# A change to a kernel

A Trainium2 kernel in raw Bass. Each change is traced through the code before it is run; then its result is given, and at the end why.

## The inputs

From the reference program:

~~~python
D_MODEL = 1024
BATCH = 1
SEQ = 512
DEPTH = 1
MLA_HEADS = 8
MLA_NOPE_DIM = 64
MLA_ROPE_DIM = 32
MLA_V_DIM = 64
MLA_Q_RANK = 256
MLA_KV_RANK = 128
MOBA_HEADS = 8
MOBA_HEAD_DIM = 64
MOBA_BLOCK = 256
MOBA_TOPK = 3
MOBA_Q_CHUNK = 32
D_FF = 4 * D_MODEL
ROPE_THETA = 10000.0
NORM_EPS = 1e-6
Q_BLOCK = 128
NEG_INF = -1e30
MLA_WIDTH = MLA_HEADS * MLA_V_DIM
MOBA_WIDTH = MOBA_HEADS * MOBA_HEAD_DIM
MIX_WIDTH = MLA_WIDTH + MOBA_WIDTH
IN_COLS = MLA_Q_RANK + MLA_KV_RANK + MLA_ROPE_DIM + 3 * MOBA_WIDTH
kernel_name = 'hymba_mla_moba_sandwich_layer'
_drawn_inputs = setup_inputs
def setup_inputs(seed: int = 0) -> dict:
    key = jax.random.key(seed)
    ks = jax.random.split(key, 14)
    def nrm(k, shape, scale):
        return jax.random.normal(k, shape, jnp.float32) * scale
    def gain(k, n):
        return 1.0 + 0.05 * jax.random.normal(k, (DEPTH, n), jnp.float32)
    return {
        'x': nrm(ks[0], (BATCH, SEQ, D_MODEL), 1.0),
        'attn_pre_g': gain(ks[1], D_MODEL),
        'w_in': nrm(ks[2], (DEPTH, D_MODEL, IN_COLS), D_MODEL ** -0.5),
        'mla_q_norm_g': gain(ks[3], MLA_Q_RANK),
        'w_mla_q_up': nrm(ks[4], (DEPTH, MLA_Q_RANK, MLA_HEADS * (MLA_NOPE_DIM + MLA_ROPE_DIM)), MLA_Q_RANK ** -0.5),
        'mla_kv_norm_g': gain(ks[5], MLA_KV_RANK),
        'w_mla_kv_up': nrm(ks[6], (DEPTH, MLA_KV_RANK, MLA_HEADS * (MLA_NOPE_DIM + MLA_V_DIM)), MLA_KV_RANK ** -0.5),
        'w_out': nrm(ks[7], (DEPTH, MIX_WIDTH, D_MODEL), MIX_WIDTH ** -0.5),
        'attn_post_g': gain(ks[8], D_MODEL),
        'mlp_pre_g': gain(ks[9], D_MODEL),
        'w_up': nrm(ks[10], (DEPTH, D_MODEL, D_FF), D_MODEL ** -0.5),
        'w_down': nrm(ks[11], (DEPTH, D_FF, D_MODEL), D_FF ** -0.5),
        'mlp_post_g': gain(ks[12], D_MODEL),
    }
def setup_inputs(seed=0):
    import zlib
    import numpy as np
    out = dict(_drawn_inputs(seed))
    spreads = {}
    factors = {}
    for name, (base, spread) in spreads.items():
        noise = np.random.default_rng([zlib.crc32(name.encode()), seed]).standard_normal(out[name].shape)
        drawn = base * np.exp(spread * noise) if base else spread * noise
        out[name] = __import__('jax').numpy.asarray(drawn.astype(out[name].dtype))
    for name, factor in factors.items():
        out[name] = (out[name] * factor).astype(out[name].dtype)
    return out
~~~

## The kernel

This version passes the check below. Parts that the changes do not touch are left out, as marked.

~~~python
from contextlib import ExitStack
import concourse.bass as bass
from concourse import mybir
F32 = mybir.dt.float32
F32R = mybir.dt.float32r
BF16 = mybir.dt.bfloat16
ALU = mybir.AluOpType
ACT = mybir.ActivationFunctionType
P = 128
EPS = 1e-6
NEG = -1e30
NOPE, ROPE, VD = 64, 32, 64
HEADS = 8
MOBA_D = 64
TOP = 512
def build(nc, x, attn_pre_g, w_in, mla_q_norm_g, w_mla_q_up, mla_kv_norm_g, w_mla_kv_up, w_out,
          attn_post_g, mlp_pre_g, w_up, w_down, mlp_post_g, rope_table, x_cols, out):
    S, D = x.shape[1], x.shape[2]
    F = w_up.shape[2]
    QR, KVR = w_mla_q_up.shape[1], w_mla_kv_up.shape[1]
    NT = S // P
# ... lines 22 to 24 left out
    HW = HEADS * MOBA_D
    QH = NOPE + ROPE
    CW = 2048
    NH = 2 * HEADS
    SCALE = [float(QH) ** -0.5] * HEADS + [float(MOBA_D) ** -0.5] * HEADS
    assert (S, D, F, NT, CA) == (512, 1024, 4096, 4, 416)
# ... lines 31 to 42 left out
    OUT_CH = [10, 11, 12, 13]
    UP_CH = 14
    DOWN_CH = UP_CH + NF // 2
    NO = len(OUT_CH)
    def w_slot(r):
        return 1 - r % 2 if r > KV_CH else r % 2
    GROUP_COLS = [(0, CA), (CA, HW), (CA + HW, HW), (CA + 2 * HW, HW)]
    TRI = NT * (NT + 1) // 2 * P
    with ExitStack() as ctx:
        def sb(name, shape, dt=F32, stack=ctx):
            return stack.enter_context(nc.sbuf_tensor(name, shape, dt))
        def sem(name):
            return ctx.enter_context(nc.semaphore(name))
# ... lines 56 to 65 left out
        with ExitStack() as inputs:
            uT_hi = sb("uT_hi", [P, ND, S], F32R, stack=inputs)
            uT_lo = sb("uT_lo", [P, ND, S], F32R, stack=inputs)
# ... lines 69 to 73 left out
        raw = [sb(f"w_raw{i}", [P, CW]) for i in range(2)]
        w_hi = [sb(f"w_hi{i}", [P, CW], F32R) for i in range(2)]
        w_lo = [sb(f"w_lo{i}", [P, CW], F32R) for i in range(2)]
        att = ExitStack()
        with ExitStack() as mla:
            cT_hi = sb("cT_hi", [P, 3, S], F32R, stack=mla)
            cT_lo = sb("cT_lo", [P, 3, S], F32R, stack=mla)
            wkv_hi = sb("wkv_hi", [P, HEADS * P], F32R, stack=mla)
            wkv_lo = sb("wkv_lo", [P, HEADS * P], F32R, stack=mla)
            q_nat = sb("q_nat", [P, NT, HEADS * QH], stack=mla)
        wo_hi = [sb(f"wo_hi{i}", [P, CW], F32R, stack=att) for i in range(2)]
        wo_lo = [sb(f"wo_lo{i}", [P, CW], F32R, stack=att) for i in range(2)]
        mq_nat = sb("mq_nat", [P, NT, HW], stack=att)
        mk_nat = sb("mk_nat", [P, NT, HW], stack=att)
        with ExitStack() as start:
            x_sb = sb("x_sb", [P, NT, D], stack=start)
            junk_pre = sb("junk_pre", [P, D], BF16, stack=start)
        v_sb = sb("v_sb", [P, 2, NT, HW], stack=att)
        qT_hi = [sb(f"qT_hi{i}", [P, S], F32R, stack=att) for i in range(2)]
        qT_lo = [sb(f"qT_lo{i}", [P, S], F32R, stack=att) for i in range(2)]
        kT_hi = [sb(f"kT_hi{i}", [P, S], F32R, stack=att) for i in range(2)]
        kT_lo = [sb(f"kT_lo{i}", [P, S], F32R, stack=att) for i in range(2)]
        with ExitStack() as pre:
            lat_g = sb("lat_g", [P, QR + KVR], stack=pre)
            rope_sb = sb("rope_sb", [P, NT, rope_table.shape[1]], stack=pre)
            cn = sb("cn", [P, NT, QR + KVR], stack=pre)
            kr = sb("kr", [P, NT, ROPE], stack=pre)
            krr = sb("krr", [P, NT, ROPE], stack=pre)
            rt1 = sb("rt1", [P, 2, HW], stack=pre)
            rt2 = sb("rt2", [P, 2, HW], stack=pre)
        probs = [sb(f"probs{i}", [P, TRI], stack=att) for i in range(2)]
        pT = [sb(f"pT{i}", [P, TRI], stack=att) for i in range(4)]
# ... lines 106 to 113 stand in the diff
        relu = sb("relu", [P, 2, S])
        c11 = relu
        def u1(t):
            return u1_t[:, TOP * t:TOP * t + TOP]
# ... lines 118 to 124 left out
        with ExitStack() as norms:
            un = sb("un", [P, D], stack=norms)
            junk_post = sb("junk_post", [P, D], BF16, stack=norms)
        stage = [sb("stage0", [P, CW])]
        r_row = sb("r_row", [P, S])
# ... lines 130 to 132 left out
        ps = [ctx.enter_context(nc.psum_tensor(f"bank{b}", [P, TOP], F32)) for b in range(8)]
# ... lines 134 to 138 left out
        raw_in = [sem(f"raw{i}_in") for i in range(2)]
# ... lines 140 to 144 left out
        wo_ready = sem("wo_ready")
        w_used = sem("w_used")
# ... lines 147 to 159 left out
        cT_full, krT_full = sem("cT_full"), sem("krT_full")
        ch, cl = sem("ch"), sem("cl")
        krh, krl = sem("krh"), sem("krl")
        qup, qup_c, q_roped = sem("qup"), sem("qup_c"), sem("q_roped")
# ... lines 164 to 169 stand in the diff
        p5_ready = sem("p5_ready")
        o_full, oh, ol = sem("o_full"), sem("oh"), sem("ol")
        y_full = sem("y_full")
        y_s = sem("y_s")
# ... lines 174 to 188 left out
        NP = NH // 2
        FIRST = HEADS // 2
        def slot(i):
            return i % 2 if i < HEADS else (i // 2 + 1) % 3
# ... lines 193 to 198 stand in the diff
            return w[:, :].rearrange("p (k h c) -> p h k c", h=HEADS, k=2)
        def prepared(i):
            return i < NH and (i < HEADS or i % 2 == 0)
        def preps(i):
            return i + 1 if i < HEADS else HEADS + (i - HEADS) // 2 + 1
        def q_bank(i):
            return (0, 2, 3)[i] if i < 3 else 5 if i <= HEADS + 2 else 6
        def k_bank(i):
            return (1, 6)[i // 2] if i < 4 else 7 if i <= HEADS + 2 else 5
        def k_preps(i):
            return i // 2 + 1
        S_AT = [(0, 0), (1, 0), (0, P), (2, 0)]
        S_ORDER = [3, 1, 0, 2]
        PAIR_AT = [((2, 3 * P), (7, 3 * P)), ((0, 0), (1, 0)), ((2, 0), (7, 0)), ((0, 0), (1, 0))]
        PAIR_ORDER = [(3, 0), (3, 1), (2, 0), (0, 0), (2, 1), (0, 1), (1, 0), (1, 1)]
        PAIR_MAXES = (1, 2, 4, 4, 6, 6, 7, 8)
        PT_AT = [(3, 0), (4, 0), (5, 0), (4, 3 * P)]
# ... lines 216 to 227 stand in the diff
            return 3 * NT + (7, 10, 11, 12)[t]
        def y_rstd(t):
            return 3 * NT + t + 1 + max(t - 2, 0)
        N1, N2, N3 = NF // 4, NF // 2, NF // 8
# ... lines 232 to 246 left out
        def d_raw(c):
            return KEPT[c] if c in KEPT else (raw + raw_more)[c % 4]
# ... lines 249 to 256 left out
        def _(sp):
            def chunk(r, src, n):
                if r - 2 in OUT_CH:
                    sp.wait_ge(wo_ready, OUT_CH.index(r - 2) + 1)
                elif r >= 2:
                    sp.wait_ge(w_ready, r - 1)
                k = src.shape[1]
                dst = raw[r % 2][:, 0:n].rearrange("p (k n) -> p k n", k=k)
# ... lines 265 to 269 left out
            def first_rows(k):
                w = slice(CA * (k % 4), CA * (k % 4) + CA)
                sp.dma_start(raw[k // 4][:, w], w_in_v[:, k, 0:CA]).then_inc(raw_in[k // 4] if k % 4 == 3 else first_in[k], 16)
# ... lines 273 to 285 left out
            chunk(Q_CH, w_q_v, 2 * HEADS * QH)
# ... lines 287 to 289 left out
            for i, r in enumerate(OUT_CH):
                chunk(r, w_out_v[:, 2 * i:2 * i + 2, :], CW)
            sp.wait_ge(o_full, NH // 2)
# ... lines 293 to 302 left out
            def up_load(i, j):
                sp.wait_ge(w_ready, i * 2 + (UP_CH + j - 1 - NO))
                sp.dma_start(raw[j][:, :].rearrange("p (k n) -> p k n", k=ND),
# ... lines 306 to 311 left out
            def down_chunk(c):
                if c < 2:
                    sp.wait_ge(w_ready, DOWN_CH + c - 1 - NO)
                elif c == 3:
                    sp.wait_ge(up_full, NF)
                elif c > 3:
# ... lines 318 to 320 left out
                elif c < N1 + N2:
# ... lines 322 to 357 left out
        def _(pool):
# ... lines 359 to 397 left out
            def out_piece(n):
                per = CW // PIECE
                c, w = n // per, slice(PIECE * (n % per), PIECE * (n % per) + PIECE)
                s = w_slot(OUT_CH[c])
                hi, lo = (w_hi[s], w_lo[s]) if c < 2 else (wo_hi[c - 2], wo_lo[c - 2])
                pool.wait_ge(wo_hi_ready, n + 1)
                last = nc.gpsimd.tensor_tensor(lo[:, w], raw[c % 2][:, w], hi[:, w].bitcast(F32), ALU.subtract)
                if n % per == per - 1:
                    last.then_inc(wo_ready, 1)
            def norm(i, t):
                pr = probs[i % 4][:, p_off(t):p_off(t) + P * (t + 1)]
# ... lines 409 to 416 stand in the diff
            for m in range(FIRST, NP):
                for n, (i, tiles) in enumerate(((2 * m, (3,)), (2 * m + 1, (3,)), (2 * m, (1, 0, 2)), (2 * m + 1, (1, 0, 2)))):
                    pool.wait_ge(s_ri, 4 * m + n + 1)
                    for t in tiles:
# ... lines 421 to 428 stand in the diff
                    rms(4, t - 2, D, h_sq(t - 2))
            for t in range(NT - 2, NT):
                rms(4, t, D, h_sq(t))
# ... lines 432 to 440 left out
        def _(act):
# ... lines 442 to 444 left out
            SLOT_LEFT = {2: (w_used, 1), 3: (proj, NT), 4: (w_used, 2), 5: (proj, 2 * NT), 6: (w_used, 3),
                         8: (proj, 3 * NT), 9: (qup, 2 * NT), 10: (w_used, 4), 11: (proj, 4 * NT),
                         12: (kT_full, HEADS // 2), 13: (kT_full, HEADS // 2), 14: (w_used, 5), 15: (w_used, 6)}
# ... lines 448 to 451 left out
            def hi_part(out, whole, scale=1.0):
                return nc.scalar.activation(out, whole, ACT.Copy, scale=scale)
            def in_hi(i):
                r, n = IN_CH[i], GROUP_COLS[i // 2][1]
                arrived(r)
                for k in range(4):
                    w, kg = slice(n * k, n * k + n), 4 * (i % 2) + k
                    last = hi_part(w_hi[w_slot(r)][:, w], raw[r % 2][:, w], g_in[:, kg:kg + 1])
                last.then_inc(wh_ready, 1)
            def first_hi(k):
                act.wait_ge(x_cols_in[k], 16)
                hi_part(uT_hi[:, k, :], x_raw[:, k, :]).then_inc(uh, 1)
# ... lines 464 to 466 left out
                w = slice(CA * (k % 4), CA * (k % 4) + CA)
                hi_part(w_hi[w_slot(k // 4)][:, w], raw[k // 4][:, w], g_in[:, k:k + 1]).then_inc(in_rows(k, first_h, wh_ready)[0], 1)
# ... lines 469 to 476 left out
            def transposed_hi(t):
                for b in range(2):
                    act.wait_ge(uT_full, 2 * t + b + 1)
                    hi_part(uT_hi[:, 4 * b:4 * b + 4, P * t:P * t + P],
# ... lines 481 to 488 left out
            for t in range(NT):
# ... lines 490 to 494 left out
                hi_part(kr[:, t, :], ps[t][:, QR + KVR:CA], r).then_inc(kr_c, 1)
            in_hi(4)
            for j in range(3):
                act.wait_ge(cT_full, j + 1)
                hi_part(cT_hi[:, j, :], ps[j][:, :]).then_inc(ch, 1)
            act.wait_ge(krT_full, 1)
            for i in range(2):
                hi_part(kT_hi[i][NOPE:QH, :], ps[3][0:ROPE, :]).then_inc(krh, 1)
            in_hi(5)
            arrived(Q_CH)
            hi_part(w_hi[Q_CH % 2][:, 0:2 * HEADS * QH], raw[Q_CH % 2][:, 0:2 * HEADS * QH]).then_inc(wh_ready, 1)
            arrived(KV_CH)
            hi_part(by_kind(wkv_hi), by_head(raw[KV_CH % 2])).then_inc(wh_ready, 1)
            in_hi(6)
            for n in range(2 * NT):
                act.wait_ge(qup, n + 1)
                nc.scalar.copy(q_nat[:, n // 2, 4 * QH * (n % 2):4 * QH * (n % 2 + 1)],
                               ps[n][:, 0:4 * QH]).then_inc(qup_c, 1)
            for t in range(NT):
                act.wait_ge(v_full, t + 1)
# ... lines 515 to 533 stand in the diff
                                     bias=nb[:, i % 4, t:t + 1], scale=-1.0,
                                     accum_out=rs[:, i % 4, t:t + 1]).then_inc(s_exp, 1)
            def exps(i, tiles):
                if i >= 4:
                    act.wait_ge(pT_full, 3 * (i - 3))
                for t in tiles:
# ... lines 540 to 542 left out
            def pair_exps(m, which):
                for n in which:
                    t, h = PAIR_ORDER[n]
                    if t == 3:
                        act.wait_ge(pT_full, 3 * (2 * m + h - 3))
                    act.wait_ge(s_nb, 2 * NT * m + PAIR_MAXES[n])
                    exp_tile(2 * m + h, t, *PAIR_AT[t][h])
            def p_part(i, n):
                if ACT_COPIES(i, n):
                    if n == 0 and i >= 4:
                        act.wait_ge(o_full, (i - 4) // 2 + 1)
                    b, to, w = PT_COPY[n]
                    act.wait_ge(pT_full, 3 * i + n + 1)
                    nc.scalar.copy(pT[i % 4][:, to:to + w], ps[b][:, 0:w]).then_inc((p3_ready, None, p5_ready)[n], 1)
            def o_part(m):
                act.wait_ge(o_full, m + 1)
                hi_part(uT_hi[:, m, :], ps[6][:, :]).then_inc(oh, 1)
            def out_piece(n):
                per = CW // PIECE
                c, w = n // per, slice(PIECE * (n % per), PIECE * (n % per) + PIECE)
                if n % per == 0:
                    arrived(OUT_CH[c])
                hi = w_hi[w_slot(OUT_CH[c])] if c < 2 else wo_hi[c - 2]
                hi_part(hi[:, w], raw[OUT_CH[c] % 2][:, w]).then_inc(wo_hi_ready, 1)
# ... lines 567 to 570 left out
            for t in range(NT):
# ... lines 572 to 577 left out
                hi_part(v_sb[:, 1, t, :], ps[4 + t][:, :], stat[:, 0, t, 3:4]).then_inc(v_ready, 1)
            p_part(0, 0)
            p_part(0, 2)
            for i in range(1, HEADS - 1):
                if i >= 2:
                    p_part(i - 1, 0)
                if i <= 4:
# ... lines 585 to 592 stand in the diff
                if i == 6:
                    k_part(HEADS + 2)
                q_part(i + 2)
                exps(i + 1, S_ORDER[1:])
                if i in (4, 5):
                    k_part(i + 3)
            for m in range(FIRST, NP):
                a, b = 2 * m - 2, 2 * m - 1
                if m == FIRST:
                    o_part(1)
                pair_exps(m, [0])
                if m == FIRST:
                    q_part(HEADS + 2)
                elif m <= FIRST + 2:
                    p_part(a - 1, 2)
                pair_exps(m, [1])
# ... lines 609 to 628 stand in the diff
                out_piece(n)
            def mlp_hi(j, r):
                act.wait_ge(raw_in[j], (r - j) * 8 + 16)
                for k in range(ND):
                    w = slice(256 * k, 256 * k + 256)
                    last = hi_part(w_hi[1 - j][:, w], raw[j][:, w], g_up[:, k:k + 1])
# ... lines 635 to 652 left out
            def down_w_hi(c):
# ... lines 654 to 658 left out
                elif c >= 2:
                    act.wait_ge(d_used, c - 1)
                for w in (slice(0, CW // 2), slice(CW // 2, CW)):
                    hi_part(w_hi[1 - c % 2][:, w], d_raw(c)[:, w]).then_inc(dwh, 1)
            def down_a_hi(c):
# ... lines 664 to 666 left out
                if c < N1:
                    act.wait_ge(a_ready, 4 * c + 4)
                    last = hi_part(a[:, :, :].rearrange("p (c m) n -> p c m n", m=2), a5[:, 2 * c:2 * c + 2, :, 0, :])
                elif c < N1 + N2:
                    q = c - N1
                    act.wait_ge(s1_ready, q // 2 + 1)
                    hi_part(a[:, 0:2, :], a5[:, q, 0, :, :])
                    hi_part(a[:, 2, :], a5[:, q, 1, 1, :])
                    last = hi_part(a[:, 3, :], s2[:, q, :])
                else:
                    q = c - N1 - N2
                    act.wait_ge(s4_ready, 2 * q + 2)
                    last = hi_part(a[:, :, :], a5[:, 4 * q:4 * q + 4, 1, 0, :])
# ... lines 680 to 724 left out
        def _(dve):
# ... lines 726 to 730 left out
            def lo_part(out, whole, hi):
                return nc.vector.tensor_tensor(out, whole, hi.bitcast(F32), ALU.subtract)
            def lo_scaled(out, whole, scale, hi):
                return nc.vector.scalar_tensor_tensor(out=out, in0=whole, scalar=scale, in1=hi.bitcast(F32),
                                                      op0=ALU.mult, op1=ALU.subtract)
            def in_lo(i):
                r, n = IN_CH[i], GROUP_COLS[i // 2][1]
                dve.wait_ge(wh_ready, r + 1)
                for k in range(4):
                    w, kg = slice(n * k, n * k + n), 4 * (i % 2) + k
                    last = lo_scaled(w_lo[w_slot(r)][:, w], raw[r % 2][:, w], g_in[:, kg:kg + 1], w_hi[w_slot(r)][:, w])
                last.then_inc(w_ready, 1)
            def first_lo(k):
                dve.wait_ge(*in_rows(k, first_h, wh_ready))
                w, s = slice(CA * (k % 4), CA * (k % 4) + CA), w_slot(k // 4)
                lo_scaled(w_lo[s][:, w], raw[k // 4][:, w], g_in[:, k:k + 1], w_hi[s][:, w]).then_inc(in_rows(k, first_ready, w_ready)[0], 1)
                dve.wait_ge(uh, k + 1)
                lo_part(uT_lo[:, k, :], x_raw[:, k, :], uT_hi[:, k, :]).then_inc(ul, 1)
            def transposed_lo(n0, t):
                for b in range(2):
                    dve.wait_ge(uh, n0 + 2 * t + b + 1)
                    sl = (slice(None), slice(4 * b, 4 * b + 4), slice(P * t, P * t + P))
                    lo_part(uT_lo[sl], ps[2 * t + b][:, :].rearrange("p (k n) -> p k n", k=4), uT_hi[sl]).then_inc(ul, 1)
# ... lines 754 to 797 left out
            for j in range(3):
                dve.wait_ge(ch, j + 1)
                lo_part(cT_lo[:, j, :], ps[j][:, :], cT_hi[:, j, :]).then_inc(cl, 1)
            dve.wait_ge(krh, 2)
            for i in range(2):
                lo_part(kT_lo[i][NOPE:QH, :], ps[3][0:ROPE, :], kT_hi[i][NOPE:QH, :]).then_inc(krl, 1)
            in_lo(5)
            dve.wait_ge(wh_ready, Q_CH + 1)
            w = slice(0, 2 * HEADS * QH)
            lo_part(w_lo[Q_CH % 2][:, w], raw[Q_CH % 2][:, w], w_hi[Q_CH % 2][:, w]).then_inc(w_ready, 1)
            dve.wait_ge(wh_ready, KV_CH + 1)
            lo_part(by_kind(wkv_lo), by_head(raw[KV_CH % 2]), by_kind(wkv_hi)).then_inc(w_ready, 1)
# ... lines 810 to 813 left out
            for t in range(NT):
                dve.wait_ge(qup_c, 2 * t + 2)
                q4 = q_nat[:, t, :].rearrange("p (h c) -> p h c", c=QH)[:, :, NOPE:QH].rearrange("p h (s d) -> p h s d", s=2)
# ... lines 817 to 832 left out
            def maxes(i, tiles):
                for t in tiles:
                    dve.wait_ge(s_full, 3 * i + min(S_ORDER.index(t) + 1, 3))
                    row_max(i, t, *S_AT[t])
            def pair_maxes(m, which):
                for n in which:
                    t, h = PAIR_ORDER[n]
                    dve.wait_ge(s_full, 6 * m + {3: 1, 2: 3, 0: 3, 1: 5}[t] + h)
                    row_max(2 * m + h, t, *PAIR_AT[t][h])
            def inverse_sums(i):
                for n, w in enumerate((slice(3, 4), slice(0, 3))):
                    dve.wait_ge(s_exp, NT * i + (1, NT)[n])
                    nc.vector.reciprocal(rs[:, i % 4, w], rs[:, i % 4, w]).then_inc(s_ri, 1)
            def pair_sums(m, n):
                dve.wait_ge(s_exp, 2 * NT * m + (1, 2, 7, 8)[n])
                w = slice(3, 4) if n < 2 else slice(0, 3)
# ... lines 849 to 865 stand in the diff
                        dve.wait_ge(o_full, (i - 4) // 2 + 1)
                    b, to, w = PT_COPY[n]
                    dve.wait_ge(pT_full, 3 * i + n + 1)
                    nc.vector.tensor_copy(pT[i % 4][:, to:to + w], ps[b][:, 0:w]).then_inc((None, p4_ready, p5_ready)[n], 1)
            def o_part(m):
                dve.wait_ge(oh, m + 1)
                lo_part(uT_lo[:, m, :], ps[6][:, :], uT_hi[:, m, :]).then_inc(ol, 1)
# ... lines 873 to 883 left out
            inverse_sums(1)
            p_part(0, 1)
            def out_piece(n):
# ... lines 887 to 893 stand in the diff
                if i >= 2:
                    inverse_sums(i)
                    p_part(i - 1, 1)
# ... lines 897 to 908 left out
            for m in range(FIRST, NP):
                a, b = 2 * m - 2, 2 * m - 1
                if m == FIRST:
                    o_part(1)
                pair_maxes(m, [0, 1, 2, 3])
                if m == FIRST:
                    q_part(HEADS + 2)
                p_part(a, 1)
                pair_sums(m, 0)
# ... lines 918 to 923 stand in the diff
                pair_sums(m, 3)
                if m < FIRST + 2:
                    k_part(2 * m + 4)
                    q_part(2 * m + 4)
# ... lines 928 to 936 stand in the diff
            def mlp_lo(j, r):
                dve.wait_ge(wh_ready, r + (1 - NO))
                for k in range(ND):
                    w = slice(256 * k, 256 * k + 256)
                    last = lo_scaled(w_lo[1 - j][:, w], raw[j][:, w], g_up[:, k:k + 1], w_hi[1 - j][:, w])
# ... lines 942 to 945 left out
            def scaled(norm, t, y, n_sq, n_rstd, n_g):
                dve.wait_ge(g_post_in, n_g)
                for b in range(2):
                    w = slice(TOP * b, TOP * b + TOP)
# ... lines 950 to 955 left out
                for b in range(2):
                    w = slice(TOP * b, TOP * b + TOP)
# ... lines 958 to 966 left out
            def down_w_lo(c):
                for n, w in enumerate((slice(0, CW // 2), slice(CW // 2, CW))):
                    dve.wait_ge(dwh, 2 * c + n + 1)
                    last = lo_part(w_lo[1 - c % 2][:, w], d_raw(c)[:, w], w_hi[1 - c % 2][:, w])
                last.then_inc(dwl, 1)
            def down_a_lo(c):
                hi, lo, a5 = a_hi[c % 3], a_lo[c % 3], pairs_of(act_sb)
                dve.wait_ge(ah, c + 1)
                if c < N1:
                    last = lo_part(lo[:, :, :].rearrange("p (c m) n -> p c m n", m=2), a5[:, 2 * c:2 * c + 2, :, 0, :],
                                   hi[:, :, :].rearrange("p (c m) n -> p c m n", m=2))
                elif c < N1 + N2:
                    q = c - N1
                    lo_part(lo[:, 0:2, :], a5[:, q, 0, :, :], hi[:, 0:2, :])
                    lo_part(lo[:, 2, :], a5[:, q, 1, 1, :], hi[:, 2, :])
                    last = lo_part(lo[:, 3, :], s2[:, q, :], hi[:, 3, :])
                else:
                    q = c - N1 - N2
                    last = lo_part(lo[:, :, :], a5[:, 4 * q:4 * q + 4, 1, 0, :], hi[:, :, :])
# ... lines 986 to 1006 left out
            def block_sums(i, j, kept=False):
# ... lines 1008 to 1012 left out
                for m, (total, a, b) in enumerate(((b11, b12, b11), (b12, b22, b12), (b22, b22, b11), (b21, b21, b22))):
# ... lines 1014 to 1016 left out
            def token_sum(n, which):
                a5, two = pairs_of(act_sb), slice(2 * n, 2 * n + 2)
# ... lines 1019 to 1052 left out
            def scaled_y(t, n):
                for b in range(2):
                    w = slice(TOP * b, TOP * b + TOP)
# ... lines 1056 to 1059 left out
            def residual(t, n, halves, ready):
                dve.wait_ge(rstd, 5 * NT + n + 1)
                for b in range(2):
                    w = slice(TOP * b, TOP * b + TOP)
# ... lines 1064 to 1117 left out
        def _(pe):
# ... lines 1119 to 1128 left out
            def first_group():
                for k in range(ND):
                    s, w = w_slot(k // 4), slice(CA * (k % 4), CA * (k % 4) + CA)
                    passes = ((uT_hi, w_hi), (uT_hi, w_lo), (uT_lo, w_hi))
# ... lines 1133 to 1148 left out
                    if k == 3:
                        last.then_inc(w_used, 1)
            def group(g, before_tile):
                n = GROUP_COLS[g][1]
                for part in range(2):
                    r = IN_CH[2 * g + part]
                    for t in range(NT):
# ... lines 1156 to 1158 left out
                        tok = slice(P * t, P * t + P)
                        for k in range(4):
                            w = slice(n * k, n * k + n)
                            last = mm3(ps[4 + t][:, 0:n], uT_hi[:, 4 * part + k, tok], uT_lo[:, 4 * part + k, tok],
                                       w_hi[w_slot(r)][:, w], w_lo[w_slot(r)][:, w], part == 0 and k == 0, part == 1 and k == 3)
                        if part == 1:
                            last.then_inc(proj, 1)
                    if part == 0:
                        last.then_inc(w_used, 1)
# ... lines 1168 to 1187 left out
            for n in range(2 * NT):
# ... lines 1189 to 1191 left out
                for k in range(2):
                    w = slice(HEADS * QH * k + 4 * QH * hf, HEADS * QH * k + 4 * QH * (hf + 1))
                    last = mm3(ps[n][:, 0:4 * QH], cT_hi[:, k, P * t:P * t + P], cT_lo[:, k, P * t:P * t + P],
                               w_hi[Q_CH % 2][:, w], w_lo[Q_CH % 2][:, w], k == 0, k == 1)
                last.then_inc(qup, 1)
            pe.wait_ge(w_ready, KV_CH + 1)
            wv_hi, wv_lo = wkv_hi[:, HEADS * NOPE:], wkv_lo[:, HEADS * NOPE:]
# ... lines 1199 to 1202 left out
                last.then_inc(v_full, 1)
            def q_prep(i):
                if prepared(i):
                    if i == 0:
# ... lines 1207 to 1213 stand in the diff
                        pe.wait_ge(p5_ready, i - 2)
                    if i == HEADS:
                        pe.wait_ge(roped, 2 * NT)
                    b, rows = q_bank(i), QH if i < HEADS else P
                    src, c0 = (q_nat, QH * i) if i < HEADS else (mq_nat, MOBA_D * (i - HEADS))
                    for t in range(NT):
                        last = nc.tensor.transpose(ps[b][0:rows, P * t:P * t + P], src[:, t, c0:c0 + rows], ident[:, :])
                    last.then_inc(qT_full, 1)
            def k_prep(i):
                if i % 2 == 0 and i < NH:
                    b = k_bank(i)
                    if i in (2, 4):
# ... lines 1226 to 1233 stand in the diff
                    else:
                        c0 = MOBA_D * (i - HEADS)
                        for t in range(NT):
                            last = nc.tensor.transpose(ps[b][:, P * t:P * t + P], mk_nat[:, t, c0:c0 + P], ident[:, :])
                    last.then_inc(kT_full, 1)
            def scores(i, tiles=range(NT)):
                if 0 in tiles:
                    pe.wait_ge(kl, 2 if i == 0 else preps(i))
                    pe.wait_ge(ql, preps(i))
                s, r = slot(i), slice(0, QH)
                for n in tiles:
# ... lines 1245 to 1247 left out
                        pe.wait_ge(s_exp, NT * (i - 1) + (n + 1 if n < 2 else NT))
                    w, tok = P * (t + 1), slice(P * t, P * t + P)
                    last = mm3(ps[b][:, c:c + w], qT_hi[s][r, tok], qT_lo[s][r, tok], kT_hi[s][r, 0:w], kT_lo[s][r, 0:w],
                               True, True)
# ... lines 1252 to 1276 stand in the diff
                elif t == 0:
                    for i in (0, 1):
                        q_prep(i)
                        k_prep(i)
                elif t == 2:
                    scores(0)
                elif t == 3:
# ... lines 1284 to 1287 left out
            def probs_T(i, tiles):
                if tiles[0] == 0:
                    pe.wait_ge(s_norm, NT * (i + 1) + (1 if i >= HEADS and i % 2 == 0 else 0))
                for k in tiles:
                    b, c = PT_AT[k]
                    if i == 0 and k == 0:
                        pe.wait_ge(ql, 3)
                        pe.wait_ge(v_ready, NT + 2)
                    if i >= 1 and k < 3:
                        pe.wait_ge((p3_ready, p4_ready, p5_ready)[k], i)
# ... lines 1298 to 1306 stand in the diff
                    if k != 1:
                        last.then_inc(pT_full, 1)
            def weighted(m, tiles):
                if 0 in tiles:
                    pe.wait_ge(p3_ready, 2 * m + 2)
# ... lines 1312 to 1318 stand in the diff
                    if k == 2:
                        pe.wait_ge(p5_ready, 2 * m + 2)
                    w = slice(PT_OFF[k], PT_OFF[k] + P * (NT - k))
                    for i in (2 * m, 2 * m + 1):
                        r0, vc = VD * (i % 2), slice(VD * (i % HEADS), VD * (i % HEADS) + VD)
                        last = nc.tensor.matmul(ps[6][r0:r0 + VD, P * k:TOP], v_sb[:, i // HEADS, k, vc], pT[i % 4][:, w],
                                                start=k == 0, stop=k == NT - 1)
                if tiles[-1] == NT - 1:
                    last.then_inc(o_full, 1)
            def out_rows(t, b, c, kk):
                tok, k = slice(P * t, P * t + P), 2 * c + kk
                s = w_slot(OUT_CH[c])
                hi, lo = (w_hi[s], w_lo[s]) if c < 2 else (wo_hi[c - 2], wo_lo[c - 2])
                w = slice(D * kk + TOP * b, D * kk + TOP * b + TOP)
                return mm3(ps[2 * t + b][:, :], uT_hi[:, k, tok], uT_lo[:, k, tok], hi[:, w], lo[:, w], k == 0, k == ND - 1)
            def out_tile(t, c):
                for kk in range(2):
# ... lines 1336 to 1346 stand in the diff
                    probs_T(i - 1, PT_ORDER[:3])
                scores(i + 1, (0,))
                if i >= 2:
                    probs_T(i - 1, PT_ORDER[3:])
# ... lines 1351 to 1362 left out
            for m in range(FIRST, NP):
                a, b = 2 * m - 2, 2 * m - 1
                pair_scores(m, (3, 2, 0))
                if m == FIRST:
                    q_prep(HEADS + 2)
                elif m <= FIRST + 2:
                    probs_T(a - 1, PT_ORDER[3:])
                probs_T(a, PT_ORDER[:3])
                weighted(m - 2, range(NT))
                pair_scores(m, (1,))
                probs_T(a, PT_ORDER[3:])
                probs_T(b, PT_ORDER[:3])
                if m < FIRST + 2:
                    k_prep(2 * m + 4)
# ... lines 1377 to 1394 stand in the diff
                    for c in (2, 3):
                        for kk in range(2):
                            last = out_rows(t, b, c, kk)
# ... lines 1398 to 1401 left out
            def up_block(bank, j, m, tok):
                for k in range(ND):
                    w = slice(256 * k + P * m, 256 * k + P * m + P)
                    last = mm3(ps[bank][:, tok], w_hi[1 - j][:, w], w_lo[1 - j][:, w], uT_hi[:, k, tok], uT_lo[:, k, tok],
                               k == 0, k == ND - 1)
                return last
            A, B = slice(0, 2 * P), slice(2 * P, 4 * P)
# ... lines 1409 to 1424 left out
            up_block(3, 1, 1, slice(0, S)).then_inc(up_full, 1)
            with pe.Fori(1, NF // 4) as i:
                for j in range(2):
                    pe.wait_ge(w_ready, i * 2 + (UP_CH + j + 1 - NO))
                    for m in range(2):
                        pe.wait_ge(relu_c, i * 4 + (2 * j + m - 3))
                        up_block(2 * j + m, j, m, slice(0, S)).then_inc(up_full, 1)
            def product(bank, t, c, q, start, stop):
                tok, w = slice(P * t, P * t + P), slice(TOP * q, TOP * q + TOP)
                return mm3(ps[bank[t]][:, :], a_hi[c % 3][:, q, tok], a_lo[c % 3][:, q, tok],
                           w_hi[1 - c % 2][:, w], w_lo[1 - c % 2][:, w], start, stop)
# ... lines 1436 to 1470 left out
def rope_constants(seq):
    import numpy as np
    cols = []
    for half in (MOBA_D // 2, ROPE // 2):
# ... lines 1475 to 1497 left out
~~~

## The check

Each version is built for the chip and then run in the instruction-level simulator with its race detector on. The run must end, and the outputs must be finite and agree with the reference within bounds. A version can fail by a data race, a semaphore race, a deadlock, NaN or inf, wrong values, a read of memory that it has not written, or a refusal by the build. The simulator fills memory that was never written with NaN and refuses most reads of bytes that still belong to an earlier tile. The race detector takes semaphore waits and drains, with what follows from them, as order. Queue order serves between TensorE's matmuls and transposes, except in the row-tile case below; on another engine it does not order a compute instruction's write after an earlier compute instruction's read, whatever the distance. It also counts as data races, when nothing orders them, two engines on one PSUM bank and 32-partition quadrant, reads included; two matmuls from different row tiles of one tiling mode into one bank and quadrant; and two Pool instructions in which different Q7 cores both read or both write the same 16 partitions, the cores being counted from each operand's start partition. A wait on an engine's compute instruction covers its earlier compute instructions. Most reads of SBUF or PSUM bytes last written under another tensor's name are refused, padding included.

## Change 1, to the kernel above

~~~diff
--- before.py
+++ after.py
@@ -106,8 +106,7 @@
         with ExitStack() as cols:
             x_raw = sb("x_raw", [P, ND, S], stack=cols)
         probs += [sb(f"probs{i}", [P, TRI], stack=att) for i in (2, 3)]
-        for name, tiles in (("qT_hi", qT_hi), ("qT_lo", qT_lo), ("kT_hi", kT_hi), ("kT_lo", kT_lo)):
-            tiles.append(sb(f"{name}2", [P, S], F32R, stack=att))
+        mqT, mkT = [[sb(f"{n}{i}", [P, S], stack=att) for i in range(3)] for n in ("mqT", "mkT")]
         att.close()
         act_sb = sb("act_sb", [P, NF, S])
         h_sb = sb("h_sb", [P, NT, D])
@@ -164,6 +163,7 @@
         v_full, v_ready = sem("v_full"), sem("v_ready")
         qT_full, qh, ql = sem("qT_full"), sem("qh"), sem("ql")
         kT_full, kh, kl = sem("kT_full"), sem("kh"), sem("kl")
+        mq_ready, mk_ready = sem("mq_ready"), sem("mk_ready")
         s_full, s_nb, s_exp = sem("s_full"), sem("s_nb"), sem("s_exp")
         s_ri, s_norm = sem("s_ri"), sem("s_norm")
         pT_full, p3_ready, p4_ready = sem("pT_full"), sem("p3_ready"), sem("p4_ready")
@@ -193,6 +193,10 @@
         SLOT_BEFORE = {HEADS + 2: HEADS - 2, HEADS + 4: HEADS - 1, HEADS + 6: HEADS + 1}
         def before(i):
             return i - 2 if i < HEADS else SLOT_BEFORE.get(i, -1)
+        def whole_q(i):
+            return mqT[slot(i)][:, :]
+        def whole_k(i):
+            return mkT[slot(i)][:, :]
         def by_head(w):
             return w[:, 0:HEADS * P].rearrange("p (h k c) -> p h k c", h=HEADS, k=2)
         def by_kind(w):
@@ -216,12 +220,11 @@
         PT_ORDER = [0, 1, 3, 2]
         PT_COPY = [(3, 0, TOP), (4, TOP, TOP), (5, 2 * TOP, 2 * P)]
         def ACT_COPIES(i, n):
-            return n == 0 or n == 2 and (i < HEADS or i % 2 == 0 or i in (HEADS - 1, HEADS + 1))
+            return n == 0 or n == 2 and (i < HEADS - 2 or i in (HEADS - 1, HEADS + 1))
         def in_rows(k, by_row, by_chunk):
             return (by_chunk, k // 4 + 1) if k % 4 == 3 else (by_row, k - k // 4 + 1)
         PIECE = 512
-        OUT_PIECES = {6: [0]}
-        PAIR_PIECES = {4: [1], 5: [2], 6: [3, 4], 7: [5, 6], 8: [7]}
+        PAIR_PIECES = {4: [0], 5: [1], 6: [2], 7: [3], 8: [4, 5, 6, 7]}
         def y_sq(t):
             return 3 * NT + 2 * t + 1 + max(t - 2, 0)
         def h_sq(t):
@@ -409,8 +412,6 @@
                 nc.gpsimd.tensor_tensor(pr, pr, rs[:, i % 4, t:t + 1].to_broadcast([P, P * (t + 1)]),
                                         ALU.mult).then_inc(s_norm, 1)
             for i in range(HEADS):
-                for n in OUT_PIECES.get(i - 1, []):
-                    out_piece(n)
                 for n, t in enumerate(S_ORDER):
                     pool.wait_ge(s_ri, 2 * i + (1 if n == 0 else 2))
                     norm(i, t)
@@ -421,8 +422,6 @@
                         norm(i, t)
                 for n in PAIR_PIECES[m]:
                     out_piece(n)
-            for n in PAIR_PIECES[NP]:
-                out_piece(n)
             for t in range(NT):
                 rms(3, t, D, y_sq(t) + 1, parts=2)
                 if t >= 2:
@@ -515,19 +514,18 @@
                 hi_part(v_sb[:, 0, t, :], ps[t][:, :]).then_inc(v_ready, 1)
             in_hi(7)
             def q_part(i):
-                if prepared(i):
+                if i < HEADS:
                     act.wait_ge(qT_full, preps(i))
                     if before(i) >= 0:
                         act.wait_ge(s_full, 3 * (before(i) + 1))
-                    rows = QH if i < HEADS else P
-                    hi_part(qT_hi[slot(i)][0:rows, :], ps[q_bank(i)][0:rows, :]).then_inc(qh, 1)
+                    hi_part(qT_hi[slot(i)][0:QH, :], ps[q_bank(i)][0:QH, :]).then_inc(qh, 1)
             def k_part(i):
-                if prepared(i):
+                if i < HEADS:
                     act.wait_ge(kT_full, k_preps(i))
                     if before(i) >= 0:
                         act.wait_ge(s_full, 3 * (before(i) + 1))
-                    r0, rows = (NOPE * (i % 2), NOPE) if i < HEADS else (0, P)
-                    hi_part(kT_hi[slot(i)][0:rows, :], ps[k_bank(i)][r0:r0 + rows, :]).then_inc(kh, 1)
+                    r0 = NOPE * (i % 2)
+                    hi_part(kT_hi[slot(i)][0:NOPE, :], ps[k_bank(i)][r0:r0 + NOPE, :]).then_inc(kh, 1)
             def exp_tile(i, t, b, c):
                 n = P * (t + 1)
                 nc.scalar.activation(probs[i % 4][:, p_off(t):p_off(t) + n], ps[b][:, c:c + n], ACT.Exp,
@@ -585,8 +583,6 @@
                     k_part(i + 2)
                 if i == 5:
                     o_part(0)
-                for n in OUT_PIECES.get(i, []):
-                    out_piece(n)
                 if i >= 2:
                     p_part(i - 1, 2)
                 exps(i + 1, S_ORDER[:1])
@@ -609,20 +605,17 @@
                 p_part(a, 0)
                 pair_exps(m, [2, 3, 4, 5])
                 o_part(m - 2)
-                pair_exps(m, [6])
-                p_part(a, 2)
-                pair_exps(m, [7])
+                pair_exps(m, [6, 7])
                 p_part(b, 0)
                 if m < FIRST + 2:
                     k_part(2 * m + 4)
                     q_part(2 * m + 4)
                 for n in PAIR_PIECES[m]:
                     out_piece(n)
+            for n in PAIR_PIECES[NP]:
+                out_piece(n)
             p_part(NH - 2, 0)
             o_part(NP - 2)
-            for n in PAIR_PIECES[NP]:
-                out_piece(n)
-            p_part(NH - 2, 2)
             p_part(NH - 1, 0)
             o_part(NP - 1)
             for n in range(8, 16):
@@ -849,17 +842,25 @@
                 r = rs[:, (2 * m + n % 2) % 4, w]
                 nc.vector.reciprocal(r, r).then_inc(s_ri, 1)
             def q_part(i):
-                if prepared(i):
+                if i >= HEADS:
+                    dve.wait_ge(qT_full, preps(i))
+                    if before(i) >= 0:
+                        dve.wait_ge(s_full, 3 * (before(i) + 1))
+                    nc.vector.tensor_copy(whole_q(i), ps[q_bank(i)][:, :]).then_inc(mq_ready, 1)
+                else:
                     dve.wait_ge(qh, preps(i))
-                    rows = QH if i < HEADS else P
                     s = slot(i)
-                    lo_part(qT_lo[s][0:rows, :], ps[q_bank(i)][0:rows, :], qT_hi[s][0:rows, :]).then_inc(ql, 1)
+                    lo_part(qT_lo[s][0:QH, :], ps[q_bank(i)][0:QH, :], qT_hi[s][0:QH, :]).then_inc(ql, 1)
             def k_part(i):
-                if prepared(i):
+                if i >= HEADS:
+                    dve.wait_ge(kT_full, k_preps(i))
+                    if before(i) >= 0:
+                        dve.wait_ge(s_full, 3 * (before(i) + 1))
+                    nc.vector.tensor_copy(whole_k(i), ps[k_bank(i)][:, :]).then_inc(mk_ready, 1)
+                else:
                     dve.wait_ge(kh, preps(i))
-                    r0, rows = (NOPE * (i % 2), NOPE) if i < HEADS else (0, P)
-                    s = slot(i)
-                    lo_part(kT_lo[s][0:rows, :], ps[k_bank(i)][r0:r0 + rows, :], kT_hi[s][0:rows, :]).then_inc(kl, 1)
+                    r0, s = NOPE * (i % 2), slot(i)
+                    lo_part(kT_lo[s][0:NOPE, :], ps[k_bank(i)][r0:r0 + NOPE, :], kT_hi[s][0:NOPE, :]).then_inc(kl, 1)
             def p_part(i, n):
                 if not ACT_COPIES(i, n):
                     if n == 1 and i >= 4:
@@ -887,7 +888,8 @@
                 per = CW // PIECE
                 c, w = n // per, slice(PIECE * (n % per), PIECE * (n % per) + PIECE)
                 dve.wait_ge(wo_hi_ready, n + 1)
-                last = lo_part(wo_lo[c - 2][:, w], raw[c % 2][:, w], wo_hi[c - 2][:, w])
+                hi, lo = (w_hi[w_slot(OUT_CH[c])], w_lo[w_slot(OUT_CH[c])]) if c < 2 else (wo_hi[c - 2], wo_lo[c - 2])
+                last = lo_part(lo[:, w], raw[c % 2][:, w], hi[:, w])
                 if n % per == per - 1:
                     last.then_inc(wo_ready, 1)
             for i in range(1, HEADS - 1):
@@ -918,6 +920,7 @@
                 pair_maxes(m, [4, 5])
                 pair_sums(m, 1)
                 pair_maxes(m, [6, 7])
+                p_part(a, 2)
                 o_part(m - 2)
                 pair_sums(m, 2)
                 p_part(b, 1)
@@ -928,9 +931,13 @@
                 else:
                     p_part(b, 2)
             p_part(NH - 2, 1)
+            p_part(NH - 2, 2)
             o_part(NP - 2)
             p_part(NH - 1, 1)
             p_part(NH - 1, 2)
+            dve.wait_ge(wo_ready, 1)
+            for n in PAIR_PIECES[NP]:
+                out_piece(n)
             o_part(NP - 1)
             for n in range(8, 16):
                 out_piece(n)
@@ -1207,7 +1214,7 @@
                         pe.wait_ge(v_ready, NT)
                         pe.wait_ge(q_roped, NT)
                     elif i == HEADS + 2:
-                        pe.wait_ge(ql, preps(HEADS))
+                        pe.wait_ge(mq_ready, 1)
                     elif i > HEADS + 2:
                         pe.wait_ge(ol, i // 2 - 3)
                     elif i >= 3:
@@ -1226,8 +1233,10 @@
                         pe.wait_ge(v_ready, NT + (3 if i == 2 else 4))
                     elif i > HEADS + 2:
                         pe.wait_ge(p5_ready, i - 5)
+                    elif i == HEADS + 2:
+                        pe.wait_ge(mk_ready, 1)
                     elif i > 4:
-                        pe.wait_ge(kl, i if i <= HEADS else preps(i) - 1)
+                        pe.wait_ge(kl, i)
                     if i < HEADS:
                         w = slice(NOPE * i, NOPE * i + 2 * NOPE)
                         last = mm3(ps[b][:, :], wkv_hi[:, w], wkv_lo[:, w], cT_hi[:, 2, :], cT_lo[:, 2, :], True, True)
@@ -1252,25 +1261,24 @@
                     if n != 2:
                         last.then_inc(s_full, 1)
             def pair_scores(m, tiles):
-                s = slot(2 * m)
                 if 3 in tiles:
-                    pe.wait_ge(kl, preps(2 * m))
-                    pe.wait_ge(ql, preps(2 * m))
+                    pe.wait_ge(mk_ready, m - FIRST + 1)
+                    pe.wait_ge(mq_ready, m - FIRST + 1)
                 for t in tiles:
                     if t == 3:
                         pe.wait_ge(s_exp, 2 * NT * m)
                     if t == 2 and m == FIRST:
-                        pe.wait_ge(kl, preps(HEADS + 2))
+                        pe.wait_ge(mk_ready, 2)
                     if t == 1:
                         pe.wait_ge(s_exp, 2 * NT * m + 2)
                     w, tok = P * (t + 1), slice(P * t, P * t + P)
-                    for n, (q, k) in enumerate(((qT_hi, kT_hi), (qT_hi, kT_lo), (qT_lo, kT_hi))):
-                        for h in range(2):
-                            b, c = PAIR_AT[t][h]
-                            r = slice(MOBA_D * h, MOBA_D * h + MOBA_D)
-                            last = nc.tensor.matmul(ps[b][:, c:c + w], q[s][r, tok], k[s][r, 0:w], start=n == 0, stop=n == 2)
-                            if n == 2 and t != 2:
-                                last.then_inc(s_full, 1)
+                    for h in range(2):
+                        b, c = PAIR_AT[t][h]
+                        r = slice(MOBA_D * h, MOBA_D * h + MOBA_D)
+                        last = nc.tensor.matmul(ps[b][:, c:c + w], whole_q(2 * m)[r, tok], whole_k(2 * m)[r, 0:w],
+                                                start=True, stop=True)
+                        if t != 2:
+                            last.then_inc(s_full, 1)
             def before_values(part, t):
                 if part == 0:
                     pe.wait_ge(qup_c, NT + t + 1)
@@ -1298,9 +1306,9 @@
                     if k == 2 and 1 <= i < HEADS - 2:
                         pe.wait_ge(ql, preps(i + 2))
                     if k == 2 and i == HEADS - 2:
-                        pe.wait_ge(ql, preps(HEADS + 2))
+                        pe.wait_ge(mq_ready, 2)
                     if k == 2 and i in (HEADS - 1, HEADS + 1):
-                        pe.wait_ge(kl, preps(i + 5))
+                        pe.wait_ge(mk_ready, (i - 1) // 2)
                     for t in range(k, NT):
                         last = nc.tensor.transpose(ps[b][:, c + P * (t - k):c + P * (t - k) + P],
                                                    probs[i % 4][:, p_off(t) + P * k:p_off(t) + P * k + P], ident[:, :])
@@ -1312,7 +1320,7 @@
                     if m >= 1:
                         pe.wait_ge(ol, m)
                     if m in (FIRST - 1, FIRST):
-                        pe.wait_ge(ql, preps(HEADS + 4) + m - (FIRST - 1))
+                        pe.wait_ge(mq_ready, m)
                 for k in tiles:
                     if k == 1:
                         pe.wait_ge(p4_ready, 2 * m + 2)
@@ -1336,11 +1344,11 @@
                     for b in range(2):
                         last = out_rows(t, b, c, kk)
                 return last
-            def out_early(c):
+            def out_ready(c):
                 pe.wait_ge(wo_ready, c + 1)
                 pe.wait_ge(s_exp, NT * NH)
                 pe.wait_ge(ol, 2 * (c + 1))
-                out_tile(0, c)
+            SPARE = ((1, 0), (3, 1))
             probs_T(0, PT_ORDER)
             for i in range(1, HEADS - 1):
                 if i >= 2:
@@ -1377,18 +1385,27 @@
                     q_prep(2 * m + 4)
                 else:
                     probs_T(b, PT_ORDER[3:])
+            out_ready(0)
+            out_tile(0, 0)
+            probs_T(NH - 2, PT_ORDER)
             weighted(NP - 2, range(NT))
-            probs_T(NH - 2, PT_ORDER)
-            out_early(0)
             probs_T(NH - 1, PT_ORDER)
-            out_early(1)
+            for t, b in SPARE:
+                for kk in range(2):
+                    out_rows(t, b, 0, kk)
             weighted(NP - 1, range(NT))
-            for c in range(2):
-                for t in range(1, NT):
-                    if c == 0 and t == NT - 1:
-                        pe.wait_ge(ol, NH // 2)
-                    last = out_tile(t, c)
-                last.then_inc(w_used, 1)
+            for t in range(1, NT):
+                for b in range(2):
+                    if (t, b) not in SPARE:
+                        for kk in range(2):
+                            if t == NT - 1:
+                                pe.wait_ge(ol, NH // 2)
+                            last = out_rows(t, b, 0, kk)
+            last.then_inc(w_used, 1)
+            out_ready(1)
+            for t in range(NT):
+                last = out_tile(t, 1)
+            last.then_inc(w_used, 1)
             pe.wait_ge(wo_ready, NO)
             for t in range(NT):
                 for b in range(2):
~~~

### Trace

1. Hunks in order.
 - SBUF: the third slots of qT/kT hi and lo (4 × [P,512] F32R) go. mqT and mkT, 3 slots each of [P,512] F32, come in.
 - Semaphores mq_ready and mk_ready; helpers whole_q and whole_k by `slot(i)`.
 - ACT_COPIES: n=2 of heads 6, 8, 10, 12 and 14 moves to Vector. OUT_PIECES goes; PAIR_PIECES becomes 4:[0], 5:[1], 6:[2], 7:[3], 8:[4..7].
 - Pool: early pieces and the tail pieces go.
 - Scalar: q_part/k_part only for MLA heads; p_part(a,2) and p_part(NH-2,2) go; the tail pieces move ahead of p_part(NH-2,0).
 - Vector: q_part/k_part copy MoBA heads whole; it gains p_part(a,2), p_part(14,2) and pieces 4..7 behind `dve.wait_ge(wo_ready, 1)`.
 - TensorE: waits renamed; pair_scores becomes one fp32 matmul per head; the output projection of chunks 0 and 1 is reordered with SPARE (banks 2 and 7).

2. Space. Growth is 6×2 KiB against 4×2 KiB, so +4 KiB while `att` is open. Printed tensors then: uT 32, raw/w_hi/w_lo 48, wo 32, mq/mk_nat 16, v_sb 16, qT/kT 16, probs 20, pT 20, mqT/mkT 12: 212 KiB, against 208 before. The passing version already holds 208 KiB plus hidden constants, so the builder's limit for this kernel is above the Trainium skill's "about 208 usable" for SBUF. The 224 KiB of SRAM leaves at most 12 KiB for hidden tensors (lines 56-65). The total cannot be formed; a residual risk stays.

3. Do the new bytes collide with x_raw or with later tensors? probs2/3 (10 KiB) and mqT (6 KiB) fill x_raw's 16 KiB; mkT lies beyond. The first MoBA copy waits for `qT_full` or `kT_full`, far past x_raw's readers on Scalar and Vector. Later tensors come after `att.close()`. The printed SP wait before the next loads is `sp.wait_ge(o_full, NH // 2)`, and o_full 8 follows every TensorE read of mqT/mkT. Lines 293-302 are left out.

4. Are mqT/mkT fully written before being read? The q transposes have `rows = ... P`, the k transposes write `ps[b][:, ...]` for four t, and the copy is of [128,512]. pair_scores(4) waits mk_ready 1 and mq_ready 1 (head 8); m=5 waits 2 (head 10), m=7 waits 4 (head 14). Only Vector increments them, in order 8, 10, 12, 14. The new branch drops `prepared(i)`: could an odd head enter? The printed calls give 10 and 2m+4 = 12, 14; the first loop's Vector calls (897-908) are left out, while Scalar's are q_part(i+2) up to 8 and k_part(7), (8), (10). None is odd above 8.

5. Slot reuse. slot(8)=2, slot(10)=0, slot(12)=1, slot(14)=2. Head 14 overwrites slot 2, and `before(14)`=9 gives `s_full` ≥ 30. Pair 4 takes s_full from 24 to 30 (t=3, 0, 1, two each), its last increment being the t=1 matmul, so all its reads are done.

6. Old counts. ql and kl now stop at 8. Remaining printed waits: `scores` preps(i) ≤ 8; probs_T k=2, i=5: preps(7)=8; `kl, i` in k_prep(8): 8. None asks for 9. k_prep(10) takes mk_ready 1, freeing bank 7; q_prep(10) takes mq_ready 1, freeing bank 5.

7. Banks 5, 6 and 7. Bank 7 holds k10 until mk_ready 2, and t=2 at m=4 waits for exactly that. Bank 5: probs_T(6) k=2 waits mq_ready 2 (head 10 copied). k12 is written after p5_ready 7 (head 6 copied), and probs_T(7) k=2 waits mk_ready (7-1)//2 = 3, that is k12. k14: probs_T(9) waits 4. Bank 6: q12 is read by mq_ready 3, waited for in weighted(3); q14 by 4, in weighted(4). All close.

8. Pair score matmuls. Head h=0 uses rows 0:64 and banks 0, 2; h=1 uses rows 64:128 and banks 1, 7. Different row tiles never share a bank. Each is a complete group, so t=0's start in bank 2 clears only bits of the finished t=2 product, and the PSUM page of the Trainium skill says data stays. Readers of t=2 wait 6m+3+h, after t=0 of the same head, so no read meets that write. Operands are fp32 in SBUF, 64 rows, at most 512 moving columns, output fp32: legal. The `then_inc` for t≠2 counts as before.

9. Can p5_ready be met by different increments, now Scalar for 0..5, 7, 9 and Vector for the rest? Copy i waits pT_full 3i+3, which needs probs_T(i) k=2, which waits p5_ready i. The increments are serialized.
 Coverage: Scalar does 0, 1..5, then a-1 = 7 (m=5) and 9 (m=6). Vector does a = 6, 8, 10, 12, b = 11, 13, then 14 and 15. Each once. Vector's n=2 copy has no o_full wait of its own; its n=1 copy of the same head waited for o_full earlier on that engine, and the wait covers the whole pT slot.

10. Can Vector's new p_part(a,2) deadlock? m=4: it waits pT_full 21 from probs_T(6) k=2. TensorE gets there after pair_scores (1,), needing s_exp 34 (Scalar exps 0 and 1, maxima already made), and weighted(2), needing ol 2 (o_part(1) at the head of the loop). mq_ready 2 comes before Vector's p_part(a,1). m=5: probs_T(8) k=2 needs p5_ready 8, from Scalar's p_part(7,2) between exps 0 and 1. That copy needs probs_T(7) k=2, which comes after pair_scores (3,2,0). m=7: p5_ready 12 is Vector's p_part(11,2) at the end of m=6. Then o_part and pair_sums 2 need exps 2..6, whose maxima are already issued. No cycle.

11. Output pieces. Piece 3 on Pool raises wo_ready to 1; Vector waits for that before pieces 4..7 and raises it to 2, so these increments are ordered. Pieces 8..15 on Vector raise it to 3 and 4. SP's chunks 12 and 13 wait 1 and 2, after all readers of raw[0] and raw[1]. w_lo slot 0 for chunk 11: Vector waits `wo_hi_ready`, and SLOT_LEFT[11] = (proj, 4*NT), used in left-out lines, guards the old readers through Scalar.

12. Tail. out_ready(0) needs wo_ready 1, hence Pool piece 3 after pair 7's norms, hence pair_sums(7,3), which follows p_part(13,1), fed by probs_T(13) already issued. s_exp 64 frees banks 0, 1, 2, 7. probs_T(14) waits s_norm 61 and the copies of 13. Scalar does hi pieces 4..7 first; chunk 11 needs nothing from this tail in the printed lines. p_part(14,0) waits o_full 6, given by weighted(5) in m=7. weighted(6) follows probs_T(14) and gives o_full 7. probs_T(15) needs p5_ready 15, Vector's p_part(14,2). weighted(7) needs ol 7 and copies 16. Vector's pieces 4..7 precede o_part(7) and wait only for Scalar pieces issued earlier.

13. Are the accumulations whole? c=0: out_tile(0) gives banks 0 and 1; SPARE gives 2 and 7; the rest is (1,1), (2,0), (2,1), (3,0), banks 3, 4, 5, 6. Each of eight banks gets k=0,1 once, start at k=0. Banks 3, 4, 5 were drained by p3/p4/p5_ready 16 in weighted(7). Bank 6 is (3,0) at t=3, behind `ol` 8. c=1 covers all with k=2,3, behind ol 4. w_used becomes 5 and 6 after chunks 0 and 1, as SLOT_LEFT 14 and 15 expect.

14. Values. An fp32 product replaces a three-pass split of the same q and k; precision does not fall.

15. Weighing. No fault was found. The riskiest new access is the write of head 14 into mqT[2]/mkT[2], closed by `dve.wait_ge(s_full, 3 * (before(i) + 1))` at 30; next is Vector's copy out of bank 5, closed by the p5_ready chain. What remains is the 4 KiB of growth beside hidden tensors and the hidden Vector calls. The forecast is a pass.

Verdict before the run: it passes the check (chance of passing: 84 in 100).

### Result

The version passed the check. It also gave the right result on a Trainium2 chip.

## Why change 1 passed

A near version failed with a semaphore race:

~~~text
SemaphoreRace: DVE (I-1949) increments semaphore 136:wo_ready from 2 to 3 and is not ordered after SP (I-97)'s wait for it >= 2, which can be met by Pool (I-484) (incremented it to 2) and also by this update: on hardware the wait may pass after either.
~~~

From that version to this one:

~~~diff
--- before.py
+++ after.py
@@ -423,6 +423,4 @@
                 for n in PAIR_PIECES[m]:
                     out_piece(n)
-            for n in PAIR_PIECES[NP]:
-                out_piece(n)
             for t in range(NT):
                 rms(3, t, D, y_sq(t) + 1, parts=2)
@@ -891,5 +889,6 @@
                 c, w = n // per, slice(PIECE * (n % per), PIECE * (n % per) + PIECE)
                 dve.wait_ge(wo_hi_ready, n + 1)
-                last = lo_part(wo_lo[c - 2][:, w], raw[c % 2][:, w], wo_hi[c - 2][:, w])
+                hi, lo = (w_hi[w_slot(OUT_CH[c])], w_lo[w_slot(OUT_CH[c])]) if c < 2 else (wo_hi[c - 2], wo_lo[c - 2])
+                last = lo_part(lo[:, w], raw[c % 2][:, w], hi[:, w])
                 if n % per == per - 1:
                     last.then_inc(wo_ready, 1)
@@ -937,4 +936,7 @@
             p_part(NH - 1, 1)
             p_part(NH - 1, 2)
+            dve.wait_ge(wo_ready, 1)
+            for n in PAIR_PIECES[NP]:
+                out_piece(n)
             o_part(NP - 1)
             for n in range(8, 16):
~~~

`wo_ready` counts finished output weight chunks, and SP waits for 1 and 2 before it reloads `raw[0]` and `raw[1]`. The riskiest point is which engine supplies each count.

In the near version Pool ran `for n in PAIR_PIECES[NP]` and its piece 7 raised the count to 2. Vector's pieces 8 to 11 stand behind `o_part(NP - 1)` and wait for `wo_hi_ready`. TensorE's `weighted(NP - 1, range(NT))`, on which that part rests, comes before `out_ready(1)`, so no wait put Vector's increment after Pool's piece 7. The message says that it is not ordered after SP's wait either: that wait for at least 2 could be met by Pool (I-484) or by DVE (I-1949). If Vector's came first, SP could refill `raw[1]` while Pool still read chunk 11.

This version removes that Pool loop and gives pieces 4 to 7 to Vector, whose `out_piece` now selects `w_hi`/`w_lo` for `c < 2`. Counts 2, 3 and 4 then come from one engine, in order. The remaining handover, from Pool's count 1 to Vector's count 2, is held by `dve.wait_ge(wo_ready, 1)` before the loop. By the printed code TensorE orders it too: `out_ready(0)` waits for `wo_ready` 1 before `probs_T(NH - 2, PT_ORDER)`, whose `pT_full` counts Vector's `p_part(NH - 2, 1)` needs. The variant without Vector's own wait is not run.

The rule comes from the message: a wait must not be satisfiable by an increment from another engine that nothing orders behind the intended one or behind the wait itself.

The trace in hindsight. The forecast was right. Step 11 decided it: Pool's piece 3 gives 1, Vector waits for that, then gives 2, 3 and 4. That counts 2 to 4 now share one engine is what the near version's failure turns on.

Step 12 is false where it says Vector's pieces 4..7 "wait only for Scalar pieces issued earlier": they also stand behind `dve.wait_ge(wo_ready, 1)`, met by Pool's piece 3. No cycle follows, since that piece needs pair 7's reciprocals, issued earlier on Vector.

The pass settles step 2's doubt that 212 KiB of printed tensors plus hidden ones fit. It also settles step 4's doubt about the left-out Vector calls and step 3's about the left-out SP loads, on which those steps partly rested.

To carry over. When work that increments a counting semaphore moves between engines, list which engine supplies each count, and check that at every handover the new engine's increment is ordered after the old engine's last count, or after the waits that this count is to meet, by its own wait or through another engine's.
